# A change to a kernel

A Trainium2 kernel in raw Bass. Each change is traced through the code before it is run; then its result is given, and at the end why.

## The inputs

From the reference program:

~~~python
D_MODEL = 1024
BATCH = 1
SEQ = 256
DEPTH = 2
MEM_LEN = 256
HEAD_DIM = 64
MIX_WIDTH = 2 * D_MODEL
SSD_WIDTH = MIX_WIDTH // 2
RWKV_WIDTH = MIX_WIDTH - SSD_WIDTH
SSD_HEADS = SSD_WIDTH // HEAD_DIM
SSD_GROUPS = 2
SSD_STATE = 128
SSD_CONV = 4
SSD_CHUNK = 128
SSD_XBC = SSD_WIDTH + 2 * SSD_GROUPS * SSD_STATE
SSD_IN = SSD_WIDTH + SSD_XBC + SSD_HEADS
RWKV_HEADS = RWKV_WIDTH // HEAD_DIM
RWKV_DECAY_LORA = 64
RWKV_ICLR_LORA = 64
RWKV_GATE_LORA = 128
RWKV_IN = 3 * RWKV_WIDTH + RWKV_DECAY_LORA + RWKV_ICLR_LORA + RWKV_GATE_LORA
EVEN_IN = SSD_IN + RWKV_IN
MOBA_HEADS = D_MODEL // HEAD_DIM
MOBA_BLOCK = 256
MOBA_TOPK = 3
MOBA_QBLOCK = 128
XATTN_HEADS = 4
XATTN_HEAD_DIM = D_MODEL // XATTN_HEADS
FFN_RAW = -(-8 * D_MODEL // 3)
FFN_HIDDEN = -(-FFN_RAW // 256) * 256
N_EVEN = (DEPTH + 1) // 2
N_ODD = DEPTH // 2
DEEPNORM_ALPHA = (2 * DEPTH) ** 0.25
DEEPNORM_BETA = (8 * DEPTH) ** -0.25
LN_EPS = 1e-5
RMS_EPS = 1e-5
RWKV_LNX_EPS = 64e-5
GRID_W = 64
def setup_inputs(seed=0):
    out = dict(first_inputs(seed))
    for name, value in second_inputs(seed + 1).items():
        if name != "x":
            out[name + "_2"] = value
    return out
def setup_inputs(seed=0):
    import zlib
    import numpy as np
    out = dict(_drawn_inputs(seed))
    spreads = {}
    factors = {'ada_b_2': 3.432,
     'norm_mix_2': 6.793,
     'norm_ffn_2': 6.605,
     'conv_b1_2': 8.0,
     'conv_dw_b_2': 8.0,
     'conv_norm_2': 8.0}
    for name, (base, spread) in spreads.items():
        noise = np.random.default_rng([zlib.crc32(name.encode()), seed]).standard_normal(out[name].shape)
        drawn = base * np.exp(spread * noise) if base else spread * noise
        out[name] = jnp.asarray(drawn.astype(out[name].dtype))
    for name, factor in factors.items():
        out[name] = (out[name] * factor).astype(out[name].dtype)
    return out
~~~

## The kernel

This version passes the check below. Parts that the changes do not touch are left out, as marked.

~~~python
import itertools
import math
from contextlib import ExitStack
import numpy as np
import concourse.bass as bass
from concourse import mybir
F32 = mybir.dt.float32
F32R = mybir.dt.float32r
ACT = mybir.ActivationFunctionType
ALU = mybir.AluOpType
AX = mybir.AxisListType
P = 128
D = 1024
DT = D // P
T = 256
C = 128
NC = T // C
HD = 64
NH = D // HD
XBC_T = 12
RW_T = 26
FFN_T = 22
SLOT = 16 * P
RING = 3
# ... lines 25 to 30 stand in the diff
KAPPA = math.exp(-0.5)
CONV_W = 31
PAD = CONV_W // 2
NEG = -1e30
NORM_TILES = 8 * T
VECTORS = [
    ("conv_w", 4 * XBC_T), ("conv_b", XBC_T), ("ssd_d", 8), ("ssd_g", 8), ("mu", RW_T), ("w0", 8),
    ("a0", 8), ("k_k", 8), ("k_a", 8), ("r_k", 8), ("lnx_g", 8), ("lnx_b", 8),
    ("mix_g", 16), ("mix_b", 16), ("xa_g", 16), ("xa_b", 16), ("ffn_g", 16), ("ffn_b", 16),
    ("cond", 16), ("ada_b", 96), ("norm_mix", 16), ("norm_ffn", 16), ("conv_b1", 16),
    ("conv_dw", CONV_W * 8), ("conv_dw_b", 8), ("conv_norm", 8), ("heads", 2), ("decay", 8),
]
VOFF, _o = {}, 0
for _n, _c in VECTORS:
    VOFF[_n] = (_o, _c)
    _o += _c
NVEC = _o
CONSTS = ["ident", "ones", "ones_model", "ones_half", "head_sum", "head_mean", "upper_strict", "upper",
          "lev0"] + [f"lev{k}" for k in range(1, 7)] + ["swap", "cond_sum"]
COFF = {n: i * P for i, n in enumerate(CONSTS)}
def shape_constants():
    s, t = np.arange(P)[:, None], np.arange(P)[None, :]
    out = {"ident": s == t, "ones": np.ones((P, P)), "ones_model": np.full((P, P), 1 / D),
           "ones_half": np.full((P, P), 1 / 512), "head_sum": s // HD == t // HD,
           "head_mean": (s // HD == t // HD) / HD, "upper_strict": s < t, "upper": s <= t}
    for k in range(7):
        b = 1 << k
        lev = (s // (2 * b) == t // (2 * b)) & (s % (2 * b) < b) & (t % (2 * b) >= b)
        out[f"lev{k}"] = lev
    out["cond_sum"] = (s % 32 == t) & (t < 2)
    out["swap"] = np.where(s == t + 64, -1.0, 0.0) + np.where(t == s + 64, 1.0, 0.0)
    return np.concatenate([out[n].astype(np.float32) for n in CONSTS], axis=1)
def attention_masks():
    q = np.arange(P)[:, None, None] + P * np.arange(2)[None, :, None]
    k = np.arange(T)[None, None, :]
    return np.where(k <= q, 0.0, NEG).astype(np.float32).reshape(P, 2 * T)
def retention_constants():
    m, t = np.arange(T)[:, None], np.arange(T)[None, :]
    fwd = np.concatenate([t + T - m, np.abs(t - m)])
    bwd = np.concatenate([T - t + m, np.abs(t - m)])
    seen_f, seen_b = (m <= t), (m >= t)
    def tiles(a):
        return a.reshape(-1, P, T).transpose(1, 0, 2).reshape(P, -1)
    dist = np.concatenate([tiles(fwd), tiles(bwd), tiles(seen_f), tiles(seen_b)], axis=1)
    inv = (np.float32(10000.0) ** (-np.arange(64, dtype=np.float32) / np.float32(64))).astype(np.float32)
    tok = np.arange(T)
    tabs = []
    for pos in (tok // 64, tok % 64):
        ang = (pos[None, :].astype(np.float32) * inv[:, None]).astype(np.float32)
        ang = np.concatenate([ang, ang], axis=0)
        tabs += [np.cos(ang), np.sin(ang)]
    order = [tabs[0], tabs[2], tabs[1], tabs[3]]
    return dist.astype(np.float32), np.concatenate(order, axis=1).astype(np.float32)
class Matrix:
    def __init__(self, name, slabs, kt=8, mo=2, row0=0):
        self.name, self.slabs, self.kt, self.mo, self.row0 = name, slabs, kt, mo, row0
        self.size = kt * mo * P
        self.share = -(-kt * mo // PARTS)
    def blocks(self, part):
        return range(self.share * part, min(self.share * part + self.share, self.kt * self.mo))
    def words(self, part):
        b = self.blocks(part)
        return b.start * P, b.stop * P
SIDE = 12
EPS_AT = {EPS5: 0, EPS6: 1}
IN_ORDER = [("xbc", 0), ("z", 0), ("xbc", 1), ("z", 1), ("xbc", 2), ("z", 2), ("xbc", 3), ("z", 3), ("xbc", 4), ("xbc", 5),
            ("rw", 12)] + [("rw", r) for r in range(12)]
M_IN = Matrix("w_in", len(IN_ORDER))
M_ADA = Matrix("w_ada", 48)
M_MIXA, M_MIXB = Matrix("w_mix0", 4), Matrix("w_mix0", 4, row0=4)
M_XQ, M_XO = ([Matrix(f"{w}{l}", 4) for l in range(2)] for w in ("w_xq", "w_xo"))
M_KV = [[Matrix("w_kv0", n, row0=r) for r, n in ((0, 4), (4, 4))], [Matrix("w_kv1", n, row0=r) for r, n in ((0, 3), (3, 1), (4, 1), (5, 3))]]
M_W13 = [Matrix(f"w13_{l}", 22) for l in range(2)]
M_W2 = [Matrix(f"w2_{l}", 16, 11, 1) for l in range(2)]
M_Q, M_K, M_V = (Matrix("w_qkv", 4, row0=4 * i) for i in range(3))
M_AOUT = Matrix("w_aout", 4)
M_C1, M_C2 = Matrix("w_c1", 8), Matrix("w_c2", 4)
M_GU0 = [Matrix("gu_0", 11, row0=11 * i) for i in range(2)]
M_DOWN0 = [Matrix("down_0", 8, 11, 1, row0=8 * i) for i in range(2)]
M_RQ, M_RK, M_RV, M_RG = (Matrix("w_ret", n, row0=r) for n, r in ((4, 0), (4, 4), (8, 8), (8, 16)))
M_ROUT = Matrix("w_rout", 8, 16, 1)
M_GU1, M_DOWN1 = Matrix("gu_1", 22), Matrix("down_1", 16, 11, 1)
class Marks:
# ... lines 114 to 116 left out
    def sem(self, group):
        if group not in self.sems:
            self.sems[group] = self.ctx.enter_context(self.nc.semaphore(group))
# ... lines 120 to 132 left out
    def prev(self, group):
        return self.sem(group), self.count[group]
# ... lines 135 to 148 left out
class Kernel:
    def __init__(self, nc, ctx, dram, out, marks):
        self.nc, self.ctx, self.dram, self.out, self.m = nc, ctx, dram, out, marks
        self.pe, self.act, self.dve, self.pool, self.sp = nc.tensor, nc.scalar, nc.vector, nc.gpsimd, nc.sync
        self.names = 0
        self.top = BASE
        self.vec = self.new("vectors", NVEC)
        self.con = self.new("constants", P * len(CONSTS))
        self.X = self.new("x", DT * T)
        self.ring = [self.new(f"ring{i}", SLOT) for i in range(RING)]
        self.piece_hi = [self.new(f"piece_hi{i}", PIECE, F32R) for i in range(PIECES)]
        self.piece_lo = [self.new(f"piece_lo{i}", PIECE, F32R) for i in range(PIECES)]
        self.mods = self.new("mods", 2 * 48 * 2)
        self.eps = self.new("eps", 8)
        self.cond32 = self.new("cond_columns", DT * 32)
        self.psum = ctx.enter_context(nc.psum_tensor("psum", [P, 8, 512], F32))
        self.norm_at = self.top
        self.norm_tiles, self.rstd, self.gains = self.new("norm_tiles", NORM_TILES), self.new("rstd", 2 * T), self.new("gains", 4 * 16)
        self.first_free = self.top
        self.order, self.rounded, self.unrounded, self.cut, self.fetched = [], [], {}, {}, 0
        self.hi_at = self.lo_at = 0
    def place(self, name, words, where, dt=F32):
        self.names += 1
        self.top = where + (words + 7) // 8 * 8
        assert self.top <= SBUF, (name, self.top)
        return self.nc.alloc_sbuf_tensor_at(f"{name}_{self.names}", [P, words], dt, offset=4 * where)
    def new(self, name, words, dt=F32):
        return self.place(name, words, self.top, dt)
    def split(self, name, words):
        return Split(self.new(name + "_hi", words, F32R), self.new(name + "_lo", words, F32R))
    def vv(self, name, lo=0, n=None):
        o, c = VOFF[name]
        return self.vec[:, o + lo:o + (c if n is None else lo + n)]
    def cc(self, name):
        return self.con[:, COFF[name]:COFF[name] + P]
    def bank(self, i, lo=0, n=512):
        return self.psum[:, i, lo:lo + n]
    def banks(self, i, n):
        return self.psum[:, i:i + n, :].rearrange("p b n -> p (b n)")
class Split:
    def __init__(self, hi, lo):
        self.hi, self.lo = hi, lo
    def __getitem__(self, sl):
        return self.hi[:, sl], self.lo[:, sl]
class Linear:
    def __init__(self, k, name, m, x, n, kind="feature", halves=1, out_by="act", freed=(), ready=None, bank0=0, depth=None, behind_of=None):
        self.behind_of = [f"{behind_of}.out{r}" for r in range(4)] if isinstance(behind_of, str) else behind_of
        self.k, self.name, self.m, self.x, self.n, self.kind = k, name, m, x, n, kind
        self.halves, self.out_by, self.freed, self.ready, self.bank0 = halves, out_by, freed, ready, bank0
        self.nb = max(1, (m.mo * n + 511) // 512)
        self.depth = depth or (4 if halves == 1 else 2) // self.nb
        self.results = m.slabs // halves
        self.behind = None
        self.first = len(k.rounded)
        self.by_tiles = bool(ready) and len(ready) > 1 and m.kt == DT and m.mo == 2
        if self.by_tiles:
            k.cut[len(k.order)] = (0, 2, 1, 3)
        k.rounded += range(len(k.order), len(k.order) + m.slabs)
        k.order += [(m, j) for j in range(m.slabs)]
    def parts_from(self, kk):
        step = self.m.kt // len(self.ready) if self.ready and self.halves == 1 else DT
        return self.ready[kk // step:kk // step + 1] if self.ready and kk % step == 0 else []
    def bank(self, j):
        return self.bank0 + j // self.halves % self.depth * self.nb
    def result(self, j):
        b, n = self.bank(j), self.m.mo * self.n
        return self.k.psum[:, b, 0:n] if self.nb == 1 else self.k.banks(b, self.nb)
    def last_piece(self, j):
        return PARTS * (self.first + j + 1)
def sp_weights(k):
    sp, m = k.sp, k.m
    place = {s: i for i, s in enumerate(k.rounded)}
    for s, (w, j) in enumerate(k.order):
        if s >= RING:
            if s - RING in place:
                sp.wait_ge(m.sem("piece_lo"), PARTS * (place[s - RING] + 1))
            else:
                sp.wait_ge(*m.at(k.unrounded[s - RING]))
        sp.dma_start(k.ring[s % RING][:, 0:w.size], k.dram[w.name][w.row0 + j, :, :]).then_inc(*m.up(f"slot_full{s % RING}", by=16))
def slot_full(k, s):
    return k.m.sem(f"slot_full{s % RING}"), 16 * (s // RING + 1)
# ... lines 230 to 238 stand in the diff
            act.wait_ge(*slot_full(k, s))
        if p >= PIECES:
            act.wait_ge(m.sem("piece_used"), p - PIECES + 1)
        act.activation(k.piece_hi[p % PIECES][:, 0:hi - lo], k.ring[s % RING][:, lo:hi], ACT.Copy).then_inc(*m.up("piece_hi"))
        k.hi_at += 1
def act_round(k, slab):
    act_piece(k, PARTS * slab + PARTS - 1)
def ahead(k, slab):
    nxt = slab + 1
# ... lines 248 to 254 stand in the diff
        dve.tensor_tensor(k.piece_lo[p % PIECES][:, 0:hi - lo], k.ring[s % RING][:, lo:hi],
                          k.piece_hi[p % PIECES][:, 0:hi - lo].bitcast(F32), ALU.subtract).then_inc(*m.up("piece_lo"))
        k.lo_at += 1
def dve_rest(k, slab):
    dve_piece(k, PARTS * slab + PARTS - 1)
def mm3(pe, out, a, c, start, stop):
    for q, (l, r) in enumerate(((a[0], c[0]), (a[0], c[1]), (a[1], c[0]))):
        ins = pe.matmul(out, l, r, start=start and q == 0, stop=stop and q == 2)
    return ins
def pe_piece(k, L, j, part):
    pe, w, n, x = k.pe, L.m, L.n, L.x
    p = (PARTS * (L.first + j) + part) % PIECES
    hi, lo = k.piece_hi[p], k.piece_lo[p]
    b0, kpart = L.bank(j), j % L.halves
    if L.kind == "feature":
        for t in w.blocks(part):
            mt, kk = t // w.kt, t % w.kt
            out = k.psum[:, b0 + mt * n // 512, mt * n % 512:mt * n % 512 + n]
            c = (t - w.blocks(part).start) * P
            if j == 0 and mt == 0:
                after(k, pe, *L.parts_from(kk))
            ins = mm3(pe, out, (hi[:, c:c + P], lo[:, c:c + P]), x(kk + kpart * w.kt), kpart == 0 and kk == 0,
                      kpart == L.halves - 1 and kk == w.kt - 1)
    else:
        for tt in range(n // P):
            out = k.psum[:, b0 + tt // 2, tt % 2 * 256:tt % 2 * 256 + 256]
            for kk in range(DT // PARTS):
                xk = tuple(a[:, tt * P:tt * P + P] for a in x(DT // PARTS * part + kk))
                ins = mm3(pe, out, xk, (hi[:, kk * 256:kk * 256 + 256], lo[:, kk * 256:kk * 256 + 256]),
                          part == 0 and kk == 0 and tt % 2 == 0, part == PARTS - 1 and kk == DT // PARTS - 1 and tt % 2 == 1)
    return ins
def pe_tiles(k, L, half):
    pe, n = k.pe, L.n
    for kk in range(4 * half, 4 * half + 4):
        after(k, pe, *L.parts_from(kk))
        for mt in range(2):
            p = (PARTS * L.first + 2 * half + mt) % PIECES
            c = kk % 4 * P
            out = k.psum[:, L.bank(0) + mt * n // 512, mt * n % 512:mt * n % 512 + n]
            first, last = (True, True) if L.nb == 2 else (mt == 0, mt == 1)
            ins = mm3(pe, out, (k.piece_hi[p][:, c:c + P], k.piece_lo[p][:, c:c + P]), L.x(kk), kk == 0 and first, kk == DT - 1 and last)
    return ins
def pe_slab(k, L, j, ops=iter(())):
    pe, m = k.pe, k.m
    by = 2 if j == 0 and L.by_tiles else 1
    for part in range(0, PARTS, by):
        p = PARTS * (L.first + j) + part
        pe.wait_ge(m.sem("piece_lo"), p + by)
        if part == 0 and j % L.halves == 0:
            r = j // L.halves
            if r == 0:
                for label in L.freed:
                    pe.wait_ge(*m.at(label))
            if r >= L.depth:
                pe.wait_ge(*m.at(f"{L.name}.out{r - L.depth}"))
            elif L.behind_of:
                pe.wait_ge(*m.at(L.behind_of[r]))
        ins = pe_tiles(k, L, part // 2) if by == 2 else pe_piece(k, L, j, part)
        ins.then_inc(*m.up("piece_used", by=by))
        next(ops, None)
def pe_warm(k, n, bank=7):
    for _ in range(n):
        k.pe.matmul(k.bank(bank), k.cc("ident"), k.con[:, 0:512], start=True, stop=True)
def pe_linear(k, L):
    for j in range(L.m.slabs):
        pe_slab(k, L, j)
        if L.behind and j % L.halves == L.halves - 1:
            L.behind.pe_behind(j // L.halves)
    k.m.name(f"{L.name}.multiplied", "piece_used")
def act_linear(k, L, take=None, ops=iter(())):
    for j in range(L.m.slabs):
        for part in range(PARTS):
            act_piece(k, PARTS * ahead(k, L.first + j) + part)
            next(ops, None)
        if take and j % L.halves == L.halves - 1:
            k.act.wait_ge(k.m.sem("piece_used"), L.last_piece(j))
            take(j // L.halves, L.result(j))
        if L.behind and j % L.halves == L.halves - 1:
            L.behind.act_behind(j // L.halves)
def dve_linear(k, L, take=None):
# ... lines 335 to 354 left out
class Start:
# ... lines 356 to 377 left out
    def dve(self):
# ... lines 379 to 387 left out
        dve.wait_ge(*m.prev("start_dve"))
        dve.wait_ge(*m.at("silu_cond"))
        dve.tensor_copy(tiles(k.cond32[:, :], 32)[:, :, 0:2], tiles(self.scond[:, :], 2)).then_inc(*m.up("start_dve", "cond32"))
class Ssd:
# ... lines 392 to 496 left out
    def dve_slot(self, slot):
        k, m, dve = self.k, self.k.m, self.k.dve
        d16 = self.d16
        def chain():
            dve.wait_ge(*m.prev("ssd_dve"))
# ... lines 502 to 561 left out
    def dve_convolve(self, t):
# ... lines 563 to 567 left out
        for w in range(4):
# ... lines 569 to 571 left out
            else:
                dve.wait_ge(*m.prev("conv_dve"))
# ... lines 574 to 576 left out
    def dve_differences(self, n, a, c, g):
# ... lines 578 to 580 left out
        if g == 0:
            dve.wait_ge(*m.prev("ssd_dve"))
            dve.tensor_copy(dT[:, :], k.psum[:, 2, 0:32]).then_inc(*m.up("ssd_dve"))
        dve.tensor_tensor(self.cb[n % 2][:, :], k.bank(2, 32, C), k.cc("upper"), ALU.mult).then_inc(*m.up("ssd_dve", f"ssd.cb{n}"))
        dve.wait_ge(*m.prev("ssd_dve"))
# ... lines 586 to 592 left out
        dve.wait_ge(*m.prev("ssd_dve"))
# ... lines 594 to 645 left out
    def dve_tail(self):
# ... lines 647 to 653 left out
        dve.wait_ge(*m.prev("ssd_dve"))
# ... lines 655 to 771 left out
def in_turn(*parts):
    left = list(parts)
    while left:
# ... lines 775 to 794 left out
class Rwkv:
# ... lines 796 to 831 left out
    def dve_scans(self, tt):
        k, m, dve = self.k, self.k.m, self.k.dve
        for t in tt:
# ... lines 835 to 837 left out
            ins.then_inc(*m.up("rwkv_dve"))
# ... lines 839 to 848 left out
    def act_prepare(self):
# ... lines 850 to 857 left out
        act.wait_ge(*m.prev("rwkv_act"))
# ... lines 859 to 862 left out
    def pool_prepare(self):
# ... lines 864 to 866 left out
        pool.wait_ge(*m.prev("rwkv_pool"))
        pool.tensor_tensor(tiles(self.AK[:, :], T), tiles(self.AK[:, :], T), cols(k.vv("k_a"), T), ALU.mult).then_inc(*m.up("rwkv_pool", "rwkv.ak"))
    def dve_prepare(self):
        k, m, dve = self.k, self.k.m, self.k.dve
        def chain():
            dve.wait_ge(*m.prev("rwkv_dve"))
        after(k, dve, "shifted", "ssd.end_in")
        dve.tensor_tensor(tiles(self.KK[:, :], T), tiles(self.Kr, T), cols(k.vv("k_k"), T), ALU.mult).then_inc(*m.up("rwkv_dve", "rwkv.kk_raw"))
# ... lines 875 to 877 left out
        dve.tensor_copy(self.edge[:, 0:16], q3[:, :, C // 2 - 1]).then_inc(*m.up("rwkv_dve"))
        dve.wait_ge(*k.m.at("rwkv.kk_norm"))
        dve.tensor_scalar(self.SQ[:, :], k.banks(0, 4), 1e-24, None, ALU.max).then_inc(*m.up("rwkv_dve", "rwkv.kk_max"))
        for t in range(DT):
# ... lines 882 to 884 left out
            dve.tensor_tensor(two, two, cols(self.edge[:, 2 * t:2 * t + 2], C), ALU.subtract).then_inc(*m.up("rwkv_dve", f"rwkv.cs{t}"))
        chain()
        e3 = self.edge[:, :].rearrange("p (w t c) -> p w t c", w=2, c=2)
        dve.tensor_tensor(e3[:, 1, :, 0], q3.rearrange("p (t c) n -> p t c n", c=2)[:, :, 0, C - 1], e3[:, 0, :, 1], ALU.add).then_inc(*m.up("rwkv_dve"))
        after(k, dve, "rwkv.kk_inv", "rwkv.ak")
        for t in range(DT):
            kk, bv, kr = (tile_of(a, t) for a in (self.KK, self.BV, self.Kr))
            dve.tensor_tensor(kk, kk, tile_of(self.SQ, t), ALU.mult).then_inc(*m.up("rwkv_dve"))
            dve.scalar_tensor_tensor(kr, tile_of(self.AK, t), 1.0, kr, ALU.add, ALU.mult)
            chain()
            dve.tensor_tensor(bv, bv, kk, ALU.mult).then_inc(*m.up("rwkv_dve", f"rwkv.prepared{t}"))
# ... lines 896 to 1014 left out
    def dve_pairs(self, w):
# ... lines 1016 to 1020 left out
        for q in range(w.p, DT, 2):
            cs, rr, kr, bv, kk = (tile_of(a, q) for a in (self.CS, self.Rr, self.Kr, self.BV, self.KK))
            dve.wait_ge(*m.prev("rwkv_dve"))
            dve.tensor_tensor(DE, cs, tile_of(self.SG, q), ALU.subtract).then_inc(*m.up("rwkv_dve", f"rw{q}.de_in"))
# ... lines 1025 to 1029 left out
            dve.scalar_tensor_tensor(w.ar4[:, :, 0, :], tiles(kk, C), -1.0, tiles(DE, C), ALU.mult, ALU.mult).then_inc(*m.up("rwkv_dve", f"rw{q}.aa"))
            yield
            dve.wait_ge(*m.at(f"rw{q}.gb_p"))
            dve.tensor_tensor(tiles(w.GB[:, :], 256), two, rows(up2, 4), ALU.mult).then_inc(*m.up("rwkv_dve", f"rw{q}.gb"))
            dve.wait_ge(*m.prev("rwkv_dve"))
            dve.tensor_tensor(t4, w.gb4[:, :, 0, :], rows(k.cc("lev0"), 4), ALU.mult).then_inc(*m.up("rwkv_dve"))
            dve.wait_ge(*m.prev("rwkv_dve"))
            dve.tensor_tensor(t4, t4, rows(k.cc("ident"), 4), ALU.add).then_inc(*m.up("rwkv_dve", f"rw{q}.xt0"))
            yield
            dve.wait_ge(*m.at(f"rw{q}.gk_p"))
            dve.tensor_tensor(tiles(w.GK[:, :], 256), two, rows(up2, 4), ALU.mult).then_inc(*m.up("rwkv_dve", f"rw{q}.gk"))
            dve.scalar_tensor_tensor(kk, rr, k.vv("r_k", q, 1), kr, ALU.mult, ALU.mult).then_inc(*m.up("rwkv_dve", f"rw{q}.rk"))
            yield
            yield
            for lev in range(1, 7):
                yield
                if lev < 6:
                    dve.wait_ge(*m.at(f"rw{q}.q{lev}"))
                    dve.tensor_tensor(w.XI[:, :], w.XI[:, :], k.bank(w.L1), ALU.add).then_inc(*m.up("rwkv_dve", f"rw{q}.x{lev}"))
                dve.wait_ge(*m.at(f"rw{q}.qt{lev}"))
                dve.tensor_tensor(w.XT[:, :], w.XT[:, :], k.bank(w.L2), ALU.add).then_inc(*m.up("rwkv_dve", f"rw{q}.xt{lev}"))
                yield
            for c in range(NC):
# ... lines 1053 to 1055 left out
                if c == 0:
                    after(k, dve, f"rw{q}.st_p", "rwkv.fac")
                    dve.scalar_tensor_tensor(w.ST, k.bank(w.L2, 0, P), self.fac[:, q:q + 1], k.cc("head_sum"), ALU.mult, ALU.mult).then_inc(*m.up("rwkv_dve", f"rw{q}.st"))
# ... lines 1059 to 1062 left out
                ins.then_inc(*m.up("rwkv_dve", f"rw{q}.y{c}"))
                yield
            dve.wait_ge(*m.at(f"rw{q}.bonus_p"))
            dve.tensor_tensor(kk, tile_of(self.Vr, q), k.bank(w.L0, 0, T), ALU.mult).then_inc(*m.up("rwkv_dve", f"rw{q}.bonus"))
# ... lines 1067 to 1094 left out
    def dve_loop(self):
        in_turn(self.dve_pairs(self.pairs[0]), self.skewed(self.dve_pairs(self.pairs[1])), in_row(self.ssd.dve_tail(), self.ada.dve()))
        self.k.m.name("rwkv.loop.dve", "rwkv_dve")
    def pool_loop(self):
        in_turn(self.pool_pairs(self.pairs[0]), self.skewed(self.pool_pairs(self.pairs[1])))
        self.k.m.name("rwkv.loop.pool", "rwkv_pool")
    HALVES = (range(0, 4), range(4, 8))
    def pe_finish(self):
        k, m, pe, st = self.k, self.k.m, self.k.pe, self.st
        after(k, pe, "rwkv.loop.dve", "rwkv.loop.act")
        for h in range(2):
            self.heads_of(self.CS, h, f"rwkv.ym{h}")
        pe_warm(k, 2, 3)
        pe_slab(k, self.A, 0)
        for h in range(2):
            pe.wait_ge(*m.at(f"rwkv.y_sq{h}"))
            self.heads_of(self.SG, h, f"rwkv.yv{h}")
        pe_slab(k, self.A, 1)
        pe_slab(k, self.A, 2)
        after(k, pe, "load.g2", "rwkv.y_ln1")
        for kk in range(DT):
            ins = pe.matmul(k.bank(4 + kk // 2, kk % 2 * T, T), st.g2[:, kk * P:kk * P + P], self.gl, start=True, stop=True)
        ins.then_inc(*m.up("rwkv_pe", "rwkv.g"))
        pe_slab(k, self.A, 3)
        pe.wait_ge(*m.at("mixa.out0"))
        pe_warm(k, 4, 0)
    def heads_of(self, src, h, label):
        k = self.k
        for kk in self.HALVES[h]:
            ins = k.pe.matmul(k.bank(4 + kk // 2, kk % 2 * T, T), k.cc("head_mean"), tile_of(src, kk), start=True, stop=True)
        ins.then_inc(*k.m.up("rwkv_pe", label))
    def act_finish(self):
        k, m, act, st = self.k, self.k.m, self.k.act, self.st
        after(k, act, "ssd.end", "rwkv.loop.pe", "rwkv.loop.dve", "rwkv.loop.pool")
        act.activation(self.msA.hi[:, :], st.mix[:, :], ACT.Copy).then_inc(*m.up("rwkv_act", "rwkv.ms_hi"))
        act_round(k, self.A.first)
        for h in range(2):
            w = slice(h * 4 * T, h * 4 * T + 4 * T)
            act.wait_ge(*m.at(f"rwkv.y_c{h}"))
            act.activation(self.SG[:, w], self.CS[:, w], ACT.Square).then_inc(*m.up("rwkv_act", f"rwkv.y_sq{h}"))
        act_round(k, self.A.first + 1)
        for h in range(2):
            w = slice(h * 4 * T, h * 4 * T + 4 * T)
            act.wait_ge(*m.at(f"rwkv.yv{h}"))
            act.activation(self.BV[:, w], k.banks(4 + 2 * h, 2), ACT.Ln, bias=k.eps[:, 4:5]).then_inc(*m.up("rwkv_act", f"rwkv.y_ln{h}"))
        act.wait_ge(*m.prev("rwkv_act"))
        for h in range(2):
            w = slice(h * 4 * T, h * 4 * T + 4 * T)
            act.activation(self.BV[:, w], self.BV[:, w], ACT.Exp, scale=-0.5).then_inc(*m.up("rwkv_act", f"rwkv.y_r{h}"))
        act_round(k, self.A.first + 2)
        act_round(k, self.A.first + 3)
        for t in range(DT):
            if t == 4:
                act_round(k, self.A.first + 4)
            act.wait_ge(*m.at(f"rwkv.y{t}"))
            act.activation(tile_of(self.msB.hi, t), tile_of(self.CS, t), ACT.Copy).then_inc(*m.up("rwkv_act", f"rwkv.hi{t}"))
    def dve_finish(self):
        k, m, dve, st = self.k, self.k.m, self.k.dve, self.st
        first = self.A.first
        def take(r):
            dve.wait_ge(m.sem("piece_used"), self.A.last_piece(r))
            xs = at(k.X, r, 2 * T)
            dve.scalar_tensor_tensor(xs, xs, ALPHA, self.A.result(r), ALU.mult, ALU.add).then_inc(*m.up("out_dve", f"mixa.out{r}"))
        after(k, dve, "rwkv.loop.pe", "rwkv.loop.act", "rwkv.loop.pool", "rwkv.ms_hi")
        dve.tensor_tensor(self.msA.lo[:, :], st.mix[:, :], self.msA.hi[:, :].bitcast(F32), ALU.subtract).then_inc(*m.up("rwkv_dve", "rwkv.ms_lo"))
        for h in range(2):
            w = slice(h * 4 * T, h * 4 * T + 4 * T)
            dve.wait_ge(*k.m.at(f"rwkv.ym{h}"))
            dve.tensor_tensor(self.CS[:, w], self.CS[:, w], k.banks(4 + 2 * h, 2), ALU.subtract).then_inc(*m.up("rwkv_dve", f"rwkv.y_c{h}"))
        dve_rest(k, first)
        for t in range(DT):
            kk = tile_of(self.KK, t)
            dve.tensor_scalar(kk, kk, k.vv("lnx_b", t, 1), None, ALU.add).then_inc(*m.up("rwkv_dve"))
        dve_rest(k, first + 1)
        take(0)
        for t in range(DT):
            y = tile_of(self.CS, t)
            dve.wait_ge(*k.m.at(f"rwkv.y_r{t // 4}"))
            dve.tensor_tensor(y, y, tile_of(self.BV, t), ALU.mult).then_inc(*m.up("rwkv_dve"))
            dve.wait_ge(*m.prev("rwkv_dve"))
            dve.scalar_tensor_tensor(y, y, k.vv("lnx_g", t, 1), tile_of(self.KK, t), ALU.mult, ALU.add).then_inc(*m.up("rwkv_dve"))
            if t % 2:
                dve_piece(k, PARTS * (first + 2) + t // 2)
        take(1)
        dve.wait_ge(*k.m.at("rwkv.g"))
        for t in range(DT):
            y = tile_of(self.CS, t)
            dve.tensor_tensor(y, y, k.bank(4 + t // 2, t % 2 * T, T), ALU.mult).then_inc(*m.up("rwkv_dve", f"rwkv.y{t}"))
            if t % 2:
                dve_piece(k, PARTS * (first + 3) + t // 2)
        take(2)
        for t in range(DT):
            dve.wait_ge(*k.m.at(f"rwkv.hi{t}"))
            dve.tensor_tensor(tile_of(self.msB.lo, t), tile_of(self.CS, t), tile_of(self.msB.hi, t).bitcast(F32), ALU.subtract).then_inc(*m.up("rwkv_dve", f"rwkv.lo{t}"))
            if t >= 4:
                dve_piece(k, PARTS * (first + 4) + t - 4)
        take(3)
class Residual:
    def __init__(self, k, name, m, x, halves=1, freed=(), ready=None, base=(), alpha=ALPHA, behind_of=None):
        self.k, self.base, self.alpha = k, base, alpha
        self.L = Linear(k, name, m, x, T, halves=halves, out_by="dve", freed=freed, ready=ready, behind_of=behind_of)
    def pe(self):
        pe_linear(self.k, self.L)
    def act(self, beside=None):
        k, L = self.k, self.L
        act_round(k, L.first)
        for j in range(L.m.slabs):
            act_round(k, ahead(k, L.first + j))
            if beside and j == 1:
                beside()
            if L.behind and j % L.halves == L.halves - 1:
                L.behind.act_behind(j // L.halves)
    def dve(self, beside=None):
        k, m, dve, L = self.k, self.k.m, self.k.dve, self.L
        dve_rest(k, L.first)
        after(k, dve, *self.base)
        def take(r, res):
            if beside and r == 1:
                beside()
            xs = at(k.X, r, L.m.mo * T)
            dve.scalar_tensor_tensor(xs, xs, self.alpha, res, ALU.mult, ALU.add).then_inc(*m.up("out_dve", f"{L.name}.out{r}"))
            m.name(f"{L.name}.sum{r}", "out_dve")
        dve_linear(k, L, take)
        m.name(f"{L.name}.done", "out_dve")
class Norm:
    def __init__(self, k, name, n, eps, split, src, gain, shift, streams=1, centre=False, source=None, groups=None, dst=None,
                 silu=False, bank=5, squared=None, sq_n=None):
        self.k, self.name, self.n, self.eps, self.split, self.src = k, name, n, eps, split, src
        self.gain, self.shift, self.streams, self.centre, self.dst, self.silu = gain, shift, streams, centre, dst, silu
        self.source, self.bank = source, bank
        self.squared, self.sq_n = squared or src, sq_n or n
        if source:
            per = source.m.mo
            groups = [(range(g * per, g * per + per), f"{source.name}.sum{g}") for g in range(DT // per)]
            source.behind = self
        self.groups = groups
        two = 2 * T // n
        self.units = [(range(u * two, u * two + two), f"{name}.c{u}") for u in range(DT // two)] if centre else groups
        self.done_behind = len(groups) - (1 if centre else 2) if source else 0
        self.ready = [f"{name}.lo{t}" for t in range(DT)] if split else None
        self.between = []
    def slot(self, t, n):
        o = t * n % NORM_TILES
        return self.k.norm_tiles[:, o:o + n]
    def slots(self, ts, n):
        o = ts.start * n % NORM_TILES
        return self.k.norm_tiles[:, o:o + len(ts) * n]
    def pe_mean(self, g):
        k, (ts, *written) = self.k, self.groups[g]
        after(k, k.pe, *written)
        for i, t in enumerate(ts):
            ins = k.pe.matmul(k.bank(4, 0, self.n), k.cc("ones_model"), self.src(t), start=g == 0 and i == 0,
                              stop=g == len(self.groups) - 1 and i == len(ts) - 1)
        ins.then_inc(*k.m.up("norm_pe", f"{self.name}.mean{g}"))
    def pe_var(self, u):
        k, (ts, _) = self.k, self.units[u]
        k.pe.wait_ge(*k.m.at(f"{self.name}.sq{u}"))
        lo = self.n - self.sq_n
        for t in ts:
            ins = k.pe.matmul(k.bank(self.bank, lo, self.sq_n), k.cc("ones_model"), self.slot(t, self.sq_n), start=t == 0, stop=t == DT - 1)
        ins.then_inc(*k.m.up("norm_pe", f"{self.name}.var{u}"))
    def act_square(self, u):
        k, m, (ts, written) = self.k, self.k.m, self.units[u]
        after(k, k.act, written)
        back = NORM_TILES // self.sq_n
        if ts.start >= back:
            k.act.wait_ge(*m.at(f"{self.name}.var{(ts[-1] - back) // len(ts)}"))
# ... lines 1262 to 1327 left out
    def act_high(self, t):
# ... lines 1329 to 1331 left out
        if self.silu:
            act.activation(self.dst(t), self.slot(t, n), ACT.Silu).then_inc(*m.up("norm_act", f"{nm}.y{t}"))
            act.wait_ge(*m.prev("norm_act"))
# ... lines 1335 to 1438 left out
class CrossAttention:
# ... lines 1440 to 1443 left out
        self.S, self.PT, self.st = k.new("probs", 8 * T), k.new("probs_t", 8 * T), k.new("stats", 16)
# ... lines 1445 to 1545 left out
    def dve_max(self, h):
# ... lines 1547 to 1550 left out
        dve.wait_ge(*m.prev("att_dve"))
        dve.tensor_scalar(mx, mx, -256 ** -0.5, None, ALU.mult).then_inc(*m.up("att_dve", f"{nm}.mx{h}"))
    def dve_divide(self, h):
# ... lines 1554 to 1557 left out
        dve.wait_ge(*m.prev("att_dve"))
# ... lines 1559 to 1594 left out
class Moba:
# ... lines 1596 to 1600 left out
        self.S, self.PT = ([k.new(f"{n}{i}", 2 * self.W) for i in range(4)] for n in ("probs", "probs_t"))
# ... lines 1602 to 1732 left out
    def dve_max(self, i):
# ... lines 1734 to 1739 left out
        dve.wait_ge(*m.prev("att_dve"))
        for qt in range(2):
            dve.tensor_reduce(self.maxima(i, qt), s[:, :, qt * P:P + 2 * qt * P], AX.X, ALU.max).then_inc(*m.up("att_dve"))
        dve.wait_ge(*m.prev("att_dve"))
        mx = self.st[:, 8 * i:8 * i + 4]
        dve.tensor_scalar(mx, mx, -HD ** -0.5, None, ALU.mult).then_inc(*m.up("att_dve", f"mo{i}.mx"))
    def dve_divide(self, i):
# ... lines 1747 to 1750 left out
        dve.wait_ge(*m.prev("att_dve"))
# ... lines 1752 to 1794 left out
def dve_gains(k):
    dve, m = k.dve, k.m
    for layer in range(2):
        for i, (gain, part) in enumerate((("norm_mix", 0), ("norm_ffn", 3))):
            g = k.gains[:, 16 * (2 * layer + i):16 * (2 * layer + i) + 16]
            dve.tensor_scalar(g, mod(k, layer, part + 1), 1.0, None, ALU.add).then_inc(*m.up("norm_dve"))
            dve.wait_ge(*m.prev("norm_dve"))
# ... lines 1802 to 1805 left out
class Gated:
# ... lines 1807 to 1814 left out
    def dve(self):
# ... lines 1816 to 1819 left out
        def take(r, res):
            g = k.mods[:, self.layer * 96 + self.part * 16 + r * 2 * mo:self.layer * 96 + self.part * 16 + (r + 1) * 2 * mo]
            if r:
                dve.wait_ge(*m.prev("out_dve"))
            dve.tensor_tensor(tiles(tm, T), tiles(res, T), cols(g, T), ALU.mult).then_inc(*m.up("out_dve", f"{L.name}.out{r}"))
            dve.wait_ge(*m.prev("out_dve"))
# ... lines 1826 to 1846 left out
class Conv:
# ... lines 1848 to 1923 left out
    def dve_taps(self):
        k, m, dve = self.k, self.k.m, self.k.dve
        for part in self.of_dve:
# ... lines 1927 to 1933 left out
            for t in range(1, CONV_W):
                dve.wait_ge(*m.prev("conv_dve"))
# ... lines 1936 to 1963 left out
class Retention:
# ... lines 1965 to 2071 left out
    def act_beside(self, slot):
# ... lines 2073 to 2086 left out
        if slot in (9, 11, 13, 15):
# ... lines 2088 to 2091 left out
            act.wait_ge(*m.prev("ret_act"))
# ... lines 2093 to 2130 left out
    def dve_beside(self, slot):
        k, m, dve = self.k, self.k.m, self.k.dve
        w_, x = self.w_, k.vv("decay")
        def chain():
            dve.wait_ge(*m.prev("ret_dve"))
# ... lines 2136 to 2180 left out
    def dve_turn(self, step, what, dst):
# ... lines 2182 to 2185 left out
        for i in range(2):
# ... lines 2187 to 2194 left out
            else:
                dve.wait_ge(*m.prev("ret_dve"))
# ... lines 2197 to 2200 left out
    def dve_weights(self, h):
# ... lines 2202 to 2207 left out
        dve.wait_ge(*m.prev("ret_dve"))
# ... lines 2209 to 2213 left out
        dve.wait_ge(*m.prev("ret_dve"))
# ... lines 2215 to 2474 left out
~~~

## The check

Each version is built for the chip and then run in the instruction-level simulator with its race detector on. The run must end, and the outputs must be finite and agree with the reference within bounds. A version can fail by a data race, a semaphore race, a deadlock, NaN or inf, wrong values, a read of memory that it has not written, or a refusal by the build. The simulator fills memory that was never written with NaN and refuses most reads of bytes that still belong to an earlier tile.

## Change 1, to the kernel above

~~~diff
--- before.py
+++ after.py
@@ -25,6 +25,7 @@
 PARTS = 4
 PIECE = 4 * P
 PIECES = 6
+LEAD = PIECES - PARTS
 BASE, SBUF = 4160, 57344
 ALPHA = 4.0 ** 0.25
 EPS5, EPS6, LNX_EPS = 1e-5, 1e-6, 64e-5
@@ -230,9 +231,14 @@
 def words_of(k, p):
     s = k.rounded[p // PARTS]
     return k.order[s][0].words(k.cut.get(s, range(PARTS))[p % PARTS])
+def led(k, upto):
+    last = upto // PARTS
+    while last + 1 < len(k.rounded) and PARTS * last + PARTS <= upto + LEAD and k.rounded[last + 1] == k.rounded[last] + 1:
+        last += 1
+    return min(upto + LEAD, PARTS * last + PARTS - 1)
 def act_piece(k, upto):
     act, m = k.act, k.m
-    while k.hi_at < min(upto + 1, PARTS * len(k.rounded)):
+    while k.hi_at <= led(k, upto):
         p, s = k.hi_at, k.rounded[k.hi_at // PARTS]
         lo, hi = words_of(k, p)
         if p % PARTS == 0:
@@ -248,7 +254,7 @@
     return nxt if nxt < len(k.rounded) and k.rounded[nxt] == k.rounded[slab] + 1 else slab
 def dve_piece(k, upto):
     dve, m = k.dve, k.m
-    while k.lo_at < min(upto + 1, PARTS * len(k.rounded)):
+    while k.lo_at <= led(k, upto):
         p, s = k.lo_at, k.rounded[k.lo_at // PARTS]
         lo, hi = words_of(k, p)
         dve.wait_ge(m.sem("piece_hi"), p + 1)
~~~

### Trace

1. Hunk by hunk. Hunk 1 adds `LEAD = PIECES - PARTS` = 6 - 4 = 2. Hunk 2 adds `led(k, upto)` and makes `act_piece` run while `k.hi_at <= led(k, upto)`; it touches `piece_hi`, the ring slots, and the semaphores `piece_hi`, `piece_used` and `slot_full*`. Hunk 3 does the same for `dve_piece`, with `piece_lo`. No buffer, bank or shape changes.

2. Values of `led`. For upto = 4s+3 with slab s+1 adjacent, `last` becomes s+1 and the result is min(4s+5, 4s+7) = 4s+5. For 4s+0 it is 4s+2, and for 4s+1 it is 4s+3. For 4s+2, the test 4s+4 <= 4s+4 admits the next slab and gives 4s+4. Where `k.rounded[last + 1]` is not adjacent, or none is left, the result stops at 4s+3. The old clamp to `PARTS * len(k.rounded)` is gone: does an index run out? For the last real slab the cap is 4·len-1, and `ahead` never returns beyond it. The printed direct calls go to `first + 4` at most, the first slab of the next matrix. Closed on the printed calls.

3. Can a lead write hit a piece still in use? Piece p goes to `piece_hi[p % 6]` after `act.wait_ge(m.sem("piece_used"), p - PIECES + 1)`, so for p = 10 it waits for 5: pieces 0 to 4 have been multiplied, and piece 4 owned that buffer. The wait depends on p, not on upto. DVE's read of the old hi piece precedes its `piece_lo` increment, which PE waits for before using the piece. DVE's write of lo piece 10 waits for `piece_hi` >= 11, so it inherits the same order. `by=2` for tile-cut slabs raises the count only after both pieces are used.

4. Ring slots. A lead into slab s+1 starts at p % 4 == 0, so it meets `act.wait_ge(*slot_full(k, s))`. SP refills the slot only after `piece_lo` of slab s-3 is complete, or after the unrounded label. Leading two pieces never skips `piece_lo` of an earlier slab. DVE reads the ring after `piece_hi`, hence after the load. Three consecutive slabs fit RING = 3. No race appears.

5. Could ACT now block too early? In `act_linear`, slab j, part q, old target 4(j+1)+q needed used >= 4j+q-1; the new one needs 4j+q+1. At q = 3 this is 4j+4: slab j wholly consumed, the same level `take` awaits next. At q = 0 it is 4j+1, one piece of the current slab, before `next(ops, None)`. PE runs its own op after that piece's increment, so an op of equal index is still reachable. A PE op needing an ACT op one index later would now lock; the ops themselves are left out.

6. `act_finish`, f = A.first, counts relative to 4f. `act_round(f)` reaches 5, needing used 0. `act_round(f+1)` reaches 9, needing 4: PE does slab 0 right after the `ym` matmuls, before waiting for `y_sq`. `act_round(f+2)` reaches 13, needing 8: PE slab 1 follows `yv`, and DVE supplied the last of its lo pieces in `dve_rest(first + 1)`. `act_round(f+3)` reaches 17, needing 12: slab 2, before PE waits for anything later. At t == 4, `act_round(f+4)` reaches at most 21, needing 16: slab 3, which waits on `g` and lo pieces up to 15, not on any `hi4`. No cycle.

7. `dve_finish` against that. `dve_rest(first)` wants hi to 5 and `dve_rest(first + 1)` wants hi to 9; both match ACT. In the `y_r` loop t = 1 wants 10 and t = 7 wants 13; ACT gives these after `y_r1`, with PE on slab 1. In the `g` loop t = 7 wants 17, given before ACT's `rwkv.y{t}` waits. In the last loop t = 4 wants 18, after `hi4`, which follows `act_round(f+4)`. All reachable.

8. `Residual.act`: at slab j the target needs slab j consumed before `act_behind(j)`. PE's slab j follows `pe_behind(j-1)`, which waits at most for an earlier result's `.sum` from DVE. `out{r - depth}` belongs to an earlier result. With halves = 2 the same holds. `dve_linear` is left out.

9. Remaining risk: the unprinted slot work of Ssd, Conv, Retention and `Norm.between`. Calls ending at a slab already needed half of the preceding slab, so they gain only the rest of a slab; calls at parts 0 or 1 gain a new dependence.

10. Weighing: races and wrong data are closed by the p-based waits. The riskiest new access is the ACT write of the led piece, closed by `act.wait_ge(m.sem("piece_used"), p - PIECES + 1)`. Only a deadlock in omitted slot code remains possible, and no printed line shows one. The forecast is a pass.

Verdict before the run: it passes the check (chance of passing: 64 in 100).

### Result

The version failed with a data race.

~~~text
RaceCondition: Single-core race (core 0)
READ(cum_55_103) without proper synchronization with prior op WRITE(cum_55_103) which is DVE instruction #600, but this READ is only synchronized with DVE instructions through #599.
Prior Instruction I-23319 : DVE TensorScalarPtr wait:S[rwkv_dve]>=238 out=[dt.float32@cum_55_103_set+1792:[[2048, 128], [1, 256]]] in=[dt.float32@cum_55_103_set+1792:[[2048, 128], [1, 256]], dt.float32@vectors_1_49_set+149:[[688, 128], [1, 1]], dt.float32@kk_56_104_set+1792:[[2048, 128], [1, 256]]] op0=AluOpType.mult reverse0=False op1=AluOpType.add reverse1=False apply_transpose=False is_tensor_scalar_addr=False is_scalar_tensor_tensor=True is_tensor_tensor_scan=False negate_second_output=False  update:S[rwkv_dve]++1
Current Instruction I-23338 : DVE TensorTensor out=[dt.float32@cum_55_103_set+1792:[[2048, 128], [1, 256]]] in=[dt.float32@cum_55_103_set+1792:[[2048, 128], [1, 256]], dt.float32@psum_set+3840:[[4096, 128], [1, 256]]] op=AluOpType.mult  update:S[rwkv_dve]++1
~~~

## Trying a fix

The message names DVE #600, the t = 7 `scalar_tensor_tensor` in `dve_finish`, writing the CS tile `cum_55_103`. The reader I-23338 is the t = 7 multiply by bank 7 in the next loop. The former's `rwkv_dve` >= 238 wait covers only #599, the first multiply.
Nothing waited for #600 directly. Formerly the lo piece 11, counted from `first`, followed it; PE slab 2 waited for that piece, and `rwkv.g` follows slab 2. With `LEAD`, the `while k.lo_at <= led(k, upto)` line of `dve_piece` issues piece 11 at t = 3, so `rwkv.g` no longer implies #600. Earlier tiles remain covered by the next turn's wait.
A repair must order #600 itself. One wait before the second loop does so and keeps the lead. No other printed loop shows this slip.

~~~diff
--- before.py
+++ after.py
@@ -1184,4 +1184,5 @@
         take(1)
         dve.wait_ge(*k.m.at("rwkv.g"))
+        dve.wait_ge(*m.prev("rwkv_dve"))
         for t in range(DT):
             y = tile_of(self.CS, t)
~~~

The new wait asks for `rwkv_dve` >= 239, the increment of #600, before any multiply of the second loop. That instruction is already queued ahead on DVE and depends on nothing later, so the wait cannot lock. No count or space changes. The remaining risk is a second ordering that rode on late lo pieces, or a deadlock, in slot code left out; the printed later loops hold by `rwkv.y{t}` and `rwkv.hi{t}`. A pass is more likely. Chance of passing: 72 in 100.

The patched version passed the check.

The run confirms that one wait on `rwkv_dve` is enough for the check; the patched version was not run on a chip. The patch cures the fault with a real dependence and keeps the whole lead. It orders a little more than it must: tiles 0 to 6 also wait, though the t = 7 multiply alone needs it. "covers only #599, the first multiply" is wrong: that count covers everything through #599, which is the t = 7 turn's multiply by `self.BV`.

## Why change 1 failed

The rule, from the message: a DVE read of bytes that an earlier DVE write filled must be synchronized with that write; standing later in the same queue is not enough.

On a chip, twelve DVE instructions lie between the pair, and the Trainium skill's VectorE page says one intervening DVE op removed the stale read in its measurements. Likely only the checker objects (not run).

The trace in hindsight. Step 7 walked through exactly these loops, but asked only whether counts were reachable: "All reachable." Step 3 closed only the piece buffers, and step 10 stretched that to "races and wrong data are closed by the p-based waits". Step 9 placed the remaining risk in unprinted code alone, and "Only a deadlock in omitted slot code remains possible" in step 10 is false: the race lies between printed lines. It was assumed that moving a `piece_lo` increment earlier could break nothing but buffer reuse or liveness.

The printed code shows otherwise. Of the waits between the last `scalar_tensor_tensor` on `self.CS` and the `rwkv.g` loop, none names `rwkv_dve`. Asking what makes `rwkv.g` cover that write leads to `pe_slab(k, self.A, 2)`, and step 7's own bounds (10 at t = 1, 13 at t = 7) already show the pieces of that slab moving ahead of the write.

The arithmetic of steps 2, 5, 6 and 7 stands. The deadlock left open in steps 5, 9 and 10 did not appear: the patched version keeps the same lead.

To carry over. When a change issues signalling instructions earlier on a queue, list the other reads and writes that their increments used to cover, here the last `self.CS` write before the wait on `rwkv.g`, and check that each later access that conflicts with one of them, on the same engine or another, is still ordered after it, by a direct wait or through other engines.
